# A change to a kernel

A Trainium2 kernel in raw Bass. Each change is traced through the code before it is run; then its result is given, and at the end why.

## The inputs

From the reference program:

~~~python
D_MODEL = 2048
BATCH = 1
SEQ = 256
DEPTH = 1
N_HEADS = 16
Q_LORA_RANK = 512
KV_LORA_RANK = 512
QK_NOPE_DIM = 128
QK_ROPE_DIM = 64
V_HEAD_DIM = 128
ROPE_THETA = 10000.0
ATTN_WIDTH = N_HEADS * V_HEAD_DIM
Q_BLOCK = 128
POOL_WIDTH = D_MODEL // 2
POOL_WINDOWS = (2, 4, 8, 16)
POOL_GROUPS = len(POOL_WINDOWS)
POOL_GROUP_DIM = POOL_WIDTH // POOL_GROUPS
N_MEM = 256
MEM_HEADS = 4
MEM_HEAD_DIM = D_MODEL // MEM_HEADS
D_FF = 5632
CONV_WIDTH = 3
EPS = 1e-6
IN_SIZES = (Q_LORA_RANK, KV_LORA_RANK, QK_ROPE_DIM, POOL_WIDTH, D_MODEL, D_MODEL)
D_IN = Q_LORA_RANK + KV_LORA_RANK + QK_ROPE_DIM + POOL_WIDTH + 2 * D_MODEL
kernel_name = "hybrid_mla_pool_memxattn_convffn"
_drawn_inputs = setup_inputs
def setup_inputs(seed: int = 0) -> dict:
    key = jax.random.key(seed)
    ks = iter(jax.random.split(key, 40))
    L = DEPTH
    def w(shape, fan_in):
        return jax.random.normal(next(ks), shape, jnp.float32) * fan_in ** -0.5
    def gain(shape):
        return 1.0 + 0.05 * jax.random.normal(next(ks), shape, jnp.float32)
    x = jax.random.normal(next(ks), (BATCH, SEQ, D_MODEL), jnp.float32)
    mem = jax.random.normal(next(ks), (BATCH, N_MEM, D_MODEL), jnp.float32)
    offset = jax.random.randint(next(ks), (BATCH, 1), 0, 4096, jnp.int32)
    positions = (offset + jnp.arange(SEQ, dtype=jnp.int32)[None, :]).astype(jnp.int32)
    return {
        "x": x,
        "mem": mem,
        "positions": positions,
        "g_mix_pre": gain((L, D_MODEL)),
        "w_in": w((L, D_MODEL, D_IN), D_MODEL),
        "g_q_a": gain((L, Q_LORA_RANK)),
        "w_q_b": w((L, Q_LORA_RANK, N_HEADS * (QK_NOPE_DIM + QK_ROPE_DIM)), Q_LORA_RANK),
        "g_kv_a": gain((L, KV_LORA_RANK)),
        "w_kv_b": w((L, KV_LORA_RANK, N_HEADS * (QK_NOPE_DIM + V_HEAD_DIM)), KV_LORA_RANK),
        "w_attn_br": w((L, ATTN_WIDTH, D_MODEL), ATTN_WIDTH),
        "w_pool_grp": w((L, POOL_GROUPS, POOL_GROUP_DIM, POOL_GROUP_DIM), POOL_GROUP_DIM),
        "pool_scale": gain((L, POOL_WIDTH)),
        "w_pool_br": w((L, POOL_WIDTH, D_MODEL), POOL_WIDTH),
        "w_mix_out": w((L, D_MODEL, D_MODEL), D_MODEL),
        "g_mix_post": gain((L, D_MODEL)),
        "g_mem_pre": gain((L, D_MODEL)),
        "g_mem_kv": gain((L, D_MODEL)),
        "w_mem_q": w((L, D_MODEL, D_MODEL), D_MODEL),
        "w_mem_kv": w((L, D_MODEL, 2 * D_MODEL), D_MODEL),
        "w_mem_o": w((L, D_MODEL, D_MODEL), D_MODEL),
        "g_mem_post": gain((L, D_MODEL)),
        "g_ffn_pre": gain((L, D_MODEL)),
        "w_ffn_in": w((L, D_MODEL, 2 * D_FF), D_MODEL),
        "conv_w": w((L, CONV_WIDTH, 2 * D_FF), CONV_WIDTH),
        "conv_b": 0.01 * jax.random.normal(next(ks), (L, 2 * D_FF), jnp.float32),
        "w_ffn_out": w((L, D_FF, D_MODEL), D_FF),
        "g_ffn_post": gain((L, D_MODEL)),
    }
def setup_inputs(seed=0):
    import zlib
    import numpy as np
    out = dict(_drawn_inputs(seed))
    spreads = {}
    factors = {'g_q_a': 7.245, 'g_kv_a': 4.976, 'conv_b': 7.934, 'pool_scale': 7.794}
    for name, (base, spread) in spreads.items():
        noise = np.random.default_rng([zlib.crc32(name.encode()), seed]).standard_normal(out[name].shape)
        drawn = base * np.exp(spread * noise) if base else spread * noise
        out[name] = __import__('jax').numpy.asarray(drawn.astype(out[name].dtype))
    for name, factor in factors.items():
        out[name] = (out[name] * factor).astype(out[name].dtype)
    return out
~~~

## The kernel

This version passes the check below. Parts that the changes do not touch are left out, as marked.

~~~python
from contextlib import ExitStack
import numpy as np
import concourse.bass as bass
from concourse import mybir
ALU = mybir.AluOpType
ACT = mybir.ActivationFunctionType
AX = mybir.AxisListType
F32 = mybir.dt.float32
F32R = mybir.dt.float32r
I32 = mybir.dt.int32
P = 128
NEG = -1.0e30
# ... lines 13 to 16 left out
AHEAD = 4
# ... lines 18 to 22 left out
def hybrid_layer(nc, a, out, x3_spill):
    S, D = a["x"].shape[1:]
    TT = S // P
    KD = D // P
    QL = a["w_q_b"].shape[1]
    KL = QL // P
    NH = 16
    NOPE, ROPE, VD = 128, 64, 128
    HALF = ROPE // 2
    PW = a["w_pool_br"].shape[1]
    KP = PW // P
    DFF = a["w_ffn_out"].shape[1]
    KF = DFF // P
    NC = 512
    ND = D // NC
    NF = DFF // NC
    QPAIR = 2 * (NOPE + ROPE)
    SCALE = float((NOPE + ROPE) ** -0.5)
    MHD = D // 4
    MSCALE = float(MHD ** -0.5)
    V_LAT = 0
    V_POOLIN = V_LAT + 2 * KD // 2
    V_KPE = V_POOLIN + 2 * KD // 2
    V_GRP = V_KPE + 4
    V_YP = V_GRP + 4
    V_ATT = V_YP + ND * KP // 2
    V_YA = V_ATT + NH // 2 * 12
    V_MIX = V_YA + ND * 8
    V_MKV = V_MIX + ND * 8
    V_MQ = V_MKV + 2 * ND * 8
    V_MO = V_MQ + ND * 8
# ... lines 54 to 62 stand in the diff
        plain = iter([(p, k, c) for c in range(2) for k in range(2 * groups, KF // 2)])
        return [next(forms if kind == "F" else plain) for kind in kinds]
    EACH = "FsFFsFsFFsF"
    PAIR0 = pair_units(0, G0, "s" * 17 + EACH * G0 + "s" * 3)
    PAIR1 = pair_units(1, G1, "F" + "s" * 4 + EACH[1:] + EACH * (G1 - 1) + "s" * 8)
    FOUT = PAIR0 + PAIR1
    NU = len(FOUT)
    START = (0, len(PAIR0), NU)
    FORM_END = [max(n for n in range(START[p], START[p + 1]) if FOUT[n][2] in FORMS) for p in range(2)]
    LEFT_END = [max(n for n in range(START[p], START[p + 1]) if FOUT[n][2] == 0) for p in range(2)]
    N_UNITS = V_FOUT + NU
    U_LAT, U_POOLIN, U_KPE, U_YP, U_ATT = 0, 2, 4, 5, 9
    U_YA = U_ATT + 3 * NH // 2
    U_MIX = U_YA + ND
    U_MKV = U_MIX + ND
    U_MQ = U_MKV + 2 * ND
    U_MO = U_MQ + ND
    U_FIN = U_MO + ND
    U_FOUT = U_FIN + 1
    T_X, T_Q, T_C, T_D, T_Y, T_O = 0, 8, 10, 12, 16, 20
    T_MRG = T_O + NH // 2
    T_MEM = T_MRG + 8
    T_X2 = T_MEM + 8
    T_MOUT = T_X2 + 8
    T_X3 = T_MOUT + 8
    A_SET, A_KPE, A_PAIR = 0, 2, 3
    A_MK = A_PAIR + 5 * NH // 2
    A_MQ = A_MK + 2 * ND
    N_X, N_Q, N_C, N_MEM, N_Y1, N_X2, N_Y2, N_X3, N_Y3 = range(9)
    G_MEM, G_MEMKV, G_FFN = 0, KD, 2 * KD
    G_Q, G_KV, G_POOL = 3 * KD, 3 * KD + KL, 3 * KD + 2 * KL
    NG = 3 * KD + 2 * KL + KP
    def rows(name):
        return a[name][0].rearrange("(k p) n -> p k n", p=P)
    w_in, w_qb, w_kvb = rows("w_in"), rows("w_q_b"), rows("w_kv_b")
# ... lines 98 to 106 left out
    def sem(name):
        return ctx.enter_context(nc.semaphore(name))
    raw = sb(ctx, "raw", [P, RAW_SLOTS, 2, 2 * NC])
    whi = sb(ctx, "whi", [P, AHEAD, 2 * NC], F32R)
    wlo = sb(ctx, "wlo", [P, AHEAD, 2 * NC], F32R)
# ... lines 112 to 223 left out
    w_loaded = [sem(f"w_loaded{s}") for s in range(RAW_SLOTS)]
    hi_done, lo_done, w_used = sem("hi_done"), sem("lo_done"), sem("w_used")
    acc0_ready = sem("acc0_ready")
    acc_out = [sem("acc0_out"), sem("acc1_out")]
    t_filled, t_hi, t_out = sem("t_filled"), sem("t_hi"), sem("t_out")
    at_filled, at_out = sem("at_filled"), sem("at_out")
    x_in = [sem(f"x_in{q}") for q in range(ND)]
    gm_in, g_in, c_in, pos_in = sem("gm_in"), sem("g_in"), sem("c_in"), sem("pos_in")
    ident_ok, consts_ok, pm_ok, pm_step = sem("ident_ok"), sem("consts_ok"), sem("pm_ok"), sem("pm_step")
    part_zero = sem("part_zero")
    sq_done, sum_done, var_done, std_done, rstd_done = (sem(n) for n in (
        "sq_done", "sum_done", "var_done", "std_done", "rstd_done"))
    rope_step, trig_ok, abs_ok, rope_ok, ang_ok = (sem(n) for n in (
        "rope_step", "trig_ok", "abs_ok", "rope_ok", "ang_ok"))
    s_filled, s_max, s_nmax, s_exp, s_rsum, s_norm = (sem(n) for n in (
        "s_filled", "s_max", "s_nmax", "s_exp", "s_rsum", "s_norm"))
    mp_ok, kpe_zero, kpe_copied = sem("mp_ok"), sem("kpe_zero"), sem("kpe_copied")
    mrg_mul, mrg_ok = sem("mrg_mul"), sem("mrg_ok")
    mem_in, x_again, gpost_in = sem("mem_in"), sem("x_again"), sem("gpost_in")
    y_gained, res_done = sem("y_gained"), sem("res_done")
    mv_ok, m_filled, m_max, m_nmax, m_exp, m_rsum, m_norm = (sem(n) for n in (
        "mv_ok", "m_filled", "m_max", "m_nmax", "m_exp", "m_rsum", "m_norm"))
    mpT_filled, mpT_out = sem("mpT_filled"), sem("mpT_out")
    spill, x3_in, stored = sem("spill"), sem("x3_in"), sem("stored")
    ga_filled, conv_step, gconv, uconv, gelu_ok, f_mul, f_hi, f_lo = (sem(n) for n in (
        "ga_filled", "conv_step", "gconv", "uconv", "gelu_ok", "f_mul", "f_hi", "f_lo"))
# ... lines 250 to 255 stand in the diff
    X3_FILL = ((0, 2), (0, 3))
    def x3_at(j, t):
        return 8 + X3_ORDER.index((j, t)) + 1
    def normed(n, t=TT - 1):
        return n + 1 + (t if n in (N_Y2, N_Y3) else 0) + (1 if n > N_Y2 else 0)
    def filled(f):
        return f + 1 if isinstance(f, int) and f < T_Y else f + 1 - 4
    def width(v):
        if V_KPE <= v < V_GRP:
            return 4 * ROPE
        if V_GRP <= v < V_YP:
            return 4 * P
        return 2 * NC
    def f32(ap):
        return ap.bitcast(F32)
    def kpe_halves(v):
        both = whi[:, v % AHEAD, 0:8 * ROPE].rearrange("p (k n) -> p k n", n=2 * ROPE)
        src = raw[:, (v // 2) % RAW_SLOTS, v % 2, 0:4 * ROPE].rearrange("p (k n) -> p k n", n=ROPE)
        return both[:, :, 0:ROPE], both[:, :, ROPE:2 * ROPE], src
    SQ = {}
    count = 0
    for n, parts in ((N_X, 8), (N_Q, 2), (N_C, 2), (N_MEM, 8), (N_Y1, 8), (N_X2, 8), (N_Y2, 8), (N_X3, 8), (N_Y3, 8)):
        SQ[n] = count
        count += parts
# ... lines 280 to 294 stand in the diff
    BLOCKS = []
    for n, u in enumerate(FOUT):
# ... lines 297 to 303 stand in the diff
    HOME, LANDED, FREE = {}, {}, {}
    for b in BLOCKS:
        h = min(range(2 * RAW_SLOTS), key=lambda i: holds[i] if isinstance(holds[i], int) else released_at(holds[i]))
        FREE[b] = ("low", V_FOUT + holds[h] + 1) if isinstance(holds[h], int) else released(holds[h])
# ... lines 308 to 320 stand in the diff
        def load(c, cs, src, n, kts=4):
            s = cs % RAW_SLOTS
            if not (isinstance(c, int) and c < RAW_SLOTS):
                sp.wait_ge(lo_done, 2 * c - 2 * RAW_SLOTS + 2)
            if n == NC:
                dst = raw[:, s, :, :].rearrange("p u (k n) -> p (u k) n", n=n)[:, 0:kts, :]
                sp.dma_start(dst, src).then_inc(w_loaded[s], 32)
            else:
                per = kts // 2
                for h in range(2):
                    dst = raw[:, s, h, 0:per * n].rearrange("p (k n) -> p k n", n=n)
                    sp.dma_start(dst, src[:, h * per:(h + 1) * per, :]).then_inc(w_loaded[s], 16)
        def x_quarter(q):
            sp.dma_start(bufX[:, :, q * NC:(q + 1) * NC], tok[:, :, q * NC:(q + 1) * NC]).then_inc(x_in[q], 16)
        def column(c, w, col, n=NC, kd=KD):
            for j in range(kd // 4):
                load(c + j, j, w[:, 4 * j:4 * j + 4, bass.ds(col, n)], n)
        for j, quarters in enumerate(((0,), (1, 2), (3,), ())):
            for q in quarters:
                x_quarter(q)
            load(j, j, w_in[:, 4 * j:4 * j + 4, C_Q:C_Q + NC], NC)
        for name, row, k in (("g_mem_pre", G_MEM, KD), ("g_mem_kv", G_MEMKV, KD), ("g_ffn_pre", G_FFN, KD),
                             ("g_q_a", G_Q, KL), ("g_kv_a", G_KV, KL), ("pool_scale", G_POOL, KP)):
            sp.dma_start(grow[row:row + k, :], a[name][0].rearrange("(k p) -> k p", p=P)).then_inc(g_in, 16)
        sp.dma_start(crow[:, 0:3, :], a["conv_w"][0].rearrange("c (f p) -> f c p", p=P)).then_inc(c_in, 16)
        sp.dma_start(crow[:, 3, :], a["conv_b"][0].rearrange("(f p) -> f p", p=P)).then_inc(c_in, 16)
        sp.dma_start(pos_i[:, :], a["positions"][0].rearrange("(t p) -> p t", p=P),
                     allow_slow_non_contiguous=True).then_inc(pos_in, 16)
        column(V_LAT // 2 + 4, w_in, C_Q + NC)
        for n in range(2):
            column(V_POOLIN // 2 + 4 * n, w_in, C_U + n * NC)
        for j in range(2):
            load(V_KPE // 2 + j, j, w_in[:, 8 * j:8 * j + 8, C_PE:C_PE + ROPE], ROPE, 8)
        for j in range(2):
            load(V_GRP // 2 + j, 2 + j, w_grp[:, 4 * j:4 * j + 4, :], 2 * P)
        with sp.Fori(0, ND // 2) as i:
            for m in range(2):
                for j in range(2):
                    load(V_YP // 2 + 4 * i + 2 * m + j, 2 * m + j,
                         rows("w_pool_br")[:, 4 * j:4 * j + 4, bass.ds(i * 2 * NC + m * NC, NC)], NC)
        with sp.Fori(0, NH // 4) as i:
            for m in range(2):
                c = V_ATT // 2 + 12 * i + 6 * m
                load(c, 6 * m, w_qb[:, :, bass.ds(i * 2 * QPAIR + m * QPAIR, QPAIR)], QPAIR)
                load(c + 1, 6 * m + 1, w_kvb[:, :, bass.ds(i * 2 * NC + m * NC, NC)], NC)
                for j in range(4):
                    load(c + 2 + j, 6 * m + 2 + j,
                         w_in[:, 4 * j:4 * j + 4, bass.ds(i * NC + (C_GA, C_GP)[m], NC)], NC)
        for name, v, n in (("w_attn_br", V_YA, ND), ("w_mix_out", V_MIX, ND), ("w_mem_kv", V_MKV, 2 * ND),
                           ("w_mem_q", V_MQ, ND), ("w_mem_o", V_MO, ND)):
            with sp.Fori(0, n) as i:
                column(v // 2 + 4 * i, rows(name), i * NC)
# ... lines 373 to 395 stand in the diff
            t, o = q % 2, slice(q // 2 * NC, (q // 2 + 1) * NC)
            sp.wait_ge(res_done, 16 + i + 1)
            sp.dma_start(outtok[:, t, o], y3[:, t, o]).then_inc(stored, 16)
        sp.wait_ge(stored, 16 * 8)
    @block.gpsimd
    def _(pool):
        pool.memset(ident[:, :], 0.0).then_inc(pm_step, 1)
        pool.wait_ge(pm_step, 1)
        pool.affine_select(out=ident[:, :], in_=ident[:, :], compare_op=ALU.not_equal, fill=1.0, base=0,
                           pattern=[[-1, P]], channel_multiplier=1).then_inc(ident_ok, 1)
        freq = np.float32(THETA) ** (-np.arange(0, ROPE, 2, dtype=np.float32) / np.float32(ROPE))
        for j in range(HALF):
            last = pool.memset(invf[:, j:j + 1], float(freq[j]))
        last.then_inc(consts_ok, 1)
        pool.memset(kpe[:, :, :], 0.0).then_inc(kpe_zero, 1)
        for g, w in enumerate(WINDOWS):
            pool.memset(pm1[:, g, :], 1.0 / w)
            last = pool.memset(pm0[:, g, w - 1:S], 1.0 / w)
            for t in range(w - 1):
                last = pool.memset(pm0[:, g, t:t + 1], 1.0 / (t + 1))
        last.then_inc(pm_step, 1)
        pool.wait_ge(pm_step, 2)
        n = 2
        for g, w in enumerate(WINDOWS):
            for pm, queries in ((pm0, S), (pm1, P)):
                pool.affine_select(out=pm[:, g, :], in_=pm[:, g, :], compare_op=ALU.is_ge, fill=0.0, base=0,
# ... lines 422 to 425 left out
                                   pattern=[[-1, queries]], channel_multiplier=1).then_inc(pm_step, 1)
                n += 1
                pool.wait_ge(pm_step, n)
                pool.tensor_tensor(pm[:, g, 0:P], pm[:, g, 0:P], ident[:, :], ALU.subtract).then_inc(pm_ok, 1)
        pool.memset(mask[:, :], 0.0).then_inc(mp_ok, 1)
        pool.wait_ge(mp_ok, 1)
        for b in (0, 2):
            last = pool.affine_select(out=mask[:, b * P:(b + 1) * P], in_=mask[:, b * P:(b + 1) * P],
                                      compare_op=ALU.is_ge, fill=NEG, base=0, pattern=[[-1, P]],
                                      channel_multiplier=1)
            last.then_inc(consts_ok, 1)
        with pool.Fori(0, ND) as i:
            for t in range(TT):
                pool.wait_ge(acc_out[t], U_ATT + 6 * i + 6)
                ya = bufY[:, t, bass.ds(i * NC, NC)]
                pool.tensor_tensor(ya, ya, gp_sb[:, t, :], ALU.mult).then_inc(mp_ok, 1)
        def post(n, y, gain, k, cols=ND):
            pool.wait_ge(gpost_in, 16 * (k + 1))
            for j in range(cols):
                for t in range(TT):
                    pool.wait_ge(sq_done, SQ[n] + 2 * j + t + 1)
                    ya = y[:, t, j * NC:(j + 1) * NC]
                    pool.tensor_tensor(ya, ya, gain[:, j * NC:(j + 1) * NC], ALU.mult).then_inc(y_gained, 1)
        post(N_Y1, bufY, gpost, 0)
        with pool.Fori(0, ND) as i:
            pool.wait_ge(acc_out[0], U_MQ + 1 + i)
# ... lines 452 to 457 stand in the diff
        def half(t, vs, lhs, kts, n, u, first, last):
            s = vs % AHEAD
            if first and not (isinstance(u, int) and u == 0):
                pe.wait_ge(acc_out[t], u)
            for kk, k in enumerate(kts):
                hi, lo = lhs(0, k)[:, t * P:(t + 1) * P], lhs(1, k)[:, t * P:(t + 1) * P]
                wh, wl = whi[:, s, kk * n:(kk + 1) * n], wlo[:, s, kk * n:(kk + 1) * n]
                f, l = first and kk == 0, last and kk == len(kts) - 1
                pe.matmul(acc[t][:, 0:n], hi, wh, start=f, stop=False)
                pe.matmul(acc[t][:, 0:n], hi, wl, start=False, stop=False)
                mm = pe.matmul(acc[t][:, 0:n], lo, wh, start=False, stop=l)
            return mm
        def unit(v, vs, lhs, kts, n, u, first, last):
            pe.wait_ge(lo_done, v + 1)
            mm = half(0, vs, lhs, kts, n, u, first, last)
            if last:
                mm.then_inc(acc0_ready, 1)
            half(1, vs, lhs, kts, n, u, first, last).then_inc(w_used, 1)
        def lhsA(part_, k):
            return actA[:, part_, k, :]
        def lhsB(part_, k):
            return actB[:, part_, k, :]
        def t_wait(f):
            if not (isinstance(f, int) and f < 2):
                pe.wait_ge(t_out, f - 1)
        def t_fill(f, fs, src, k, banks=tr):
            if banks is tr:
                t_wait(f)
            elif fs >= 4:
# ... lines 487 to 543 left out
        def kpe_unit(v):
            s = (V_KPE + v) % AHEAD
            pe.wait_ge(lo_done, V_KPE + v + 1)
# ... lines 547 to 570 left out
        for g in range(4):
            pe.wait_ge(lo_done, V_GRP + g + 1)
# ... lines 573 to 575 left out
            s = (V_GRP + g) % AHEAD
# ... lines 577 to 601 left out
        with pe.Fori(0, NH // 4) as i:
            for m in range(2):
                v, u, f = V_ATT + 24 * i + 12 * m, U_ATT + 6 * i + 3 * m, A_PAIR + 10 * i + 5 * m
                pair, fs = 2 * i + m, A_PAIR + 5 * m
                for k in range(12):
                    if k < 2:
                        unit(v + k, k, lambda h, kt: lat[:, h, kt, :], (2 * k, 2 * k + 1), QPAIR, u, k == 0, k == 1)
                    elif k < 4:
# ... lines 610 to 785 left out
        for k in range(4, 8):
            pe.wait_ge(lo_done, last_v + k + 1)
# ... lines 788 to 807 left out
        def turned(v, vs, m, k):
            pe.wait_ge(lo_done, v + 1)
            s = vs % AHEAD
# ... lines 811 to 838 left out
        for t in range(TT):
            for k in range(4):
                if t == 0:
                    pe.wait_ge(lo_done, V_FIN + k + 1)
# ... lines 843 to 847 left out
                if (t, k) in X3_FILL:
                    x3_fill(X3_FILL.index((t, k)) + 2)
# ... lines 850 to 856 left out
        def split3(dst, hi, lo, v, kk, first, last):
            wh, wl = whi[:, v % AHEAD, kk * NC:(kk + 1) * NC], wlo[:, v % AHEAD, kk * NC:(kk + 1) * NC]
            pe.matmul(dst, hi, wh, start=first, stop=False)
            pe.matmul(dst, hi, wl, start=False, stop=False)
            return pe.matmul(dst, lo, wh, start=False, stop=last)
        def plain(n, t, opens, closes):
            p, kp, c = FOUT[n]
            dst = bank[((B11, B12), (B21, B22))[t][c]]
            for kk in range(2):
                hi, lo = (gT[:, h, 2 * kp + kk, t * P:(t + 1) * P] for h in range(2))
                mm = split3(dst, hi, lo, V_FOUT + n, kk, opens and kk == 0, closes and kk == 1)
            return mm
        def formed(n, opens, closes):
            p, g, f = FOUT[n]
            dst = bank[{"w11": Q1, "w21": B11, "w22": B12, "f7": B21, "f4": Q5, "f6": Q6, "f5": Q7}[f]]
            for kk in range(2):
                if f == "w11":
                    hi, lo = (gT[:, h, 4 * g + kk, 0:P] for h in range(2))
                elif f == "w21":
                    hi, lo = (gT[:, h, 4 * g + 2 + kk, 0:P] for h in range(2))
                elif f == "f7":
                    hi, lo = (gT[:, h, 4 * g + 2 + kk, P:S] for h in range(2))
                else:
                    x = XS[{"f4": 0, "f6": 1, "f5": 2, "w22": 3}[f]]
                    hi, lo = (x[:, h, 2 * g + kk, :] for h in range(2))
                mm = split3(dst, hi, lo, V_FOUT + n, kk, opens and kk == 0, closes and kk == 1)
            return mm
        def banks_of(n):
            p, g, f = FOUT[n]
            if f in (0, 1):
                return ((B11, B21), (B12, B22))[f]
            return ({"w11": Q1, "w21": B11, "w22": B12, "f7": B21, "f4": Q5, "f6": Q6, "f5": Q7}[f],)
        FREED = {Q6: 1, Q7: 3, Q5: 4, B11: 5, B21: 6, B12: 7, B22: 8}
        def fout(p, to):
            span = range(START[p], START[p + 1])
            begin = {b: min(n for n in span if b in banks_of(n)) for b in range(8)}
            end = {b: max(n for n in span if b in banks_of(n)) for b in range(8)}
            for n in range(START[p], to):
# ... lines 895 to 903 stand in the diff
                for b in banks_of(n):
                    if p == 1 and begin[b] == n:
                        if b == Q1:
                            pe.wait_ge(q_copied, 1)
                        else:
                            pe.wait_ge(y_step, FREED[b])
                if FOUT[n][2] in FORMS:
                    b = banks_of(n)[0]
                    formed(n, begin[b] == n, end[b] == n).then_inc(w_used, 1)
                else:
                    for t, b in enumerate(banks_of(n)):
                        mm = plain(n, t, begin[b] == n, end[b] == n)
                    mm.then_inc(w_used, 1)
        pe.wait_ge(f_lo, 2 * NF - 2)
        pe.wait_ge(gconv, 2 * NF)
        fout(0, START[1])
        fout(1, NU - 4)
        for n in range(NU - 4, NU):
            pe.wait_ge(lo_done, V_FOUT + n + 1)
            mm = plain(n, 0, False, n == NU - 1)
        mm.then_inc(acc0_ready, 1)
        for n in range(NU - 4, NU):
            mm = plain(n, 1, False, n == NU - 1)
        mm.then_inc(w_used, 4)
    @block.scalar
    def _(act):
        def hi(v, vs):
# ... lines 931 to 935 left out
            if v >= AHEAD:
                act.wait_ge(w_used, v - AHEAD + 1)
# ... lines 938 to 942 left out
            act.activation(whi[:, vs % AHEAD, 0:w], raw[:, c, vs % 2, 0:w], ACT.Copy).then_inc(hi_done, 1)
        def hi_at(base, i, per, k):
            ks = base + k + AHEAD
# ... lines 946 to 954 left out
            act.activation(whi[:, ks % AHEAD, 0:w], raw[:, c, ks % 2, 0:w], ACT.Copy).then_inc(hi_done, 1)
# ... lines 956 to 1200 left out
        def last_head(k):
# ... lines 1202 to 1206 left out
            elif k != 6:
# ... lines 1208 to 1252 left out
        def ffn_turn(i, first):
            for k in range(16):
# ... lines 1255 to 1259 left out
                elif k % 8 == 7:
# ... lines 1261 to 1265 left out
                        act.activation(asum[:, m, 2 * b:2 * b + 2, :],
                                       psum[:, FIRST[m][b]:FIRST[m][b] + 2, 0:S], ACT.Copy).then_inc(half_out, 1)
                if first and k == 6:
                    root(N_X3)
                hi_at(V_FIN, i, 16, k)
                if first and k == 9:
                    act.wait_ge(r_filled, 1)
                    act.activation(rtok[:, :], acc[0][:, 0:S], ACT.Copy).then_inc(r_out, 1)
                if first and k == 6:
                    act.wait_ge(res_done, 16)
                    act.dma_start(x3_spill.rearrange("(t p) d -> p t d", p=P), bufX[:, :, :]).then_inc(spill, 16)
                if first and k in (2, 3):
                    x3_square(k + 2)
                if first and k == 4:
                    x3_square(6)
                    x3_square(7)
                if not first and k in (3, 6):
                    up_hi(i - 1, k // 4)
                if k == 13:
                    act.wait_ge(gconv, 2 * i + 2)
                    g = cg[:, :, :].rearrange("p f s -> p (f s)")
                    act.activation(g, g, ACT.Gelu_apprx_tanh).then_inc(gelu_ok, 1)
        ffn_turn(0, True)
        act.wait_ge(spill, 16)
        with act.Fori(1, NF) as i:
            ffn_turn(i, False)
# ... lines 1292 to 1299 stand in the diff
        def xs_split(f, j0, j1, nth):
            act.wait_ge(xs_full, nth)
            act.activation(XS[f][:, 0, j0:j1, :], XF[f][:, 1, j0:j1, :], ACT.Copy).then_inc(xs_hi, 1)
        def y_square(j, t, ready):
            act.wait_ge(y_step, ready)
            act.wait_ge(sq_done, SQ[N_Y3] + 2 * j + t)
            act.activation(dump[:, :], y3[:, t, j * NC:(j + 1) * NC], ACT.Square,
                           accum_out=part[:, N_Y3, t, j:j + 1]).then_inc(sq_done, 1)
        def q_copy(p):
            act.wait_ge(w_used, V_FOUT + FORM_END[p] + 1)
            act.activation(y3[:, 0, 2 * p * NC:(2 * p + 1) * NC], bank[Q1], ACT.Copy).then_inc(q_copied, 1)
        for n in range(NU):
            if n + AHEAD < NU:
                f_hi_of(n + AHEAD)
            if n in (3, 6):
                up_hi(NF - 1, n // 4)
            if n in (11, 12, 14, 15):
                i = (11, 12, 14, 15).index(n)
                xs_split((0, 2, 1, 3)[i], 0, 2 * G0, i + 1)
            if n == FORM_END[0] + 1:
                q_copy(0)
            if n == START[1] - 1:
                y_square(0, 0, 5)
                y_square(0, 1, 6)
            if n - START[1] in (3, 4, 5, 6):
                i = n - START[1] - 3
                xs_split((0, 2, 1, 3)[i], 2 * G0, 2 * G1, 5 + i)
# ... lines 1327 to 1329 left out
            if n == FORM_END[1] + 1:
                act.wait_ge(w_used, V_FOUT + FORM_END[1] + 1)
# ... lines 1332 to 1342 left out
    def _(dve):
        def lo(v, vs):
            c, w = (vs // 2) % RAW_SLOTS, width(vs)
            dve.wait_ge(hi_done, v + 1)
            if isinstance(v, int) and V_KPE <= v < V_GRP:
                his, los, src = kpe_halves(v)
                dve.tensor_tensor(los, src, f32(his), ALU.subtract).then_inc(lo_done, 1)
                return
            dve.tensor_tensor(wlo[:, vs % AHEAD, 0:w], raw[:, c, vs % 2, 0:w], f32(whi[:, vs % AHEAD, 0:w]),
                              ALU.subtract).then_inc(lo_done, 1)
        def lo_at(base, i, per, k):
            v = base + k + AHEAD + i * per
            if isinstance(v, int) and v >= N_UNITS:
                return
            lo(v, base + k + AHEAD if not isinstance(v, int) else v)
# ... lines 1358 to 1369 left out
        def norm(n, parts, width=D):
            dve.wait_ge(sq_done, SQ[n] + parts)
            dve.tensor_reduce(ssq[:, n, :], part[:, n, :, :], AX.X, ALU.add).then_inc(sum_done, 1)
            dve.wait_ge(sum_done, normed(n))
            dve.tensor_scalar(var[:, n, :], ssq[:, n, :], 1.0 / width, EPS, ALU.mult, ALU.add).then_inc(var_done, 1)
            dve.wait_ge(std_done, normed(n))
            dve.reciprocal(rstd[:, n, :], std[:, n, :]).then_inc(rstd_done, 1)
        def variance_of(n, t):
            o = slice(t, t + 1)
            dve.wait_ge(sq_done, SQ[n] + 6 + t + 1)
            dve.tensor_reduce(ssq[:, n, o], part[:, n, o, :], AX.X, ALU.add).then_inc(sum_done, 1)
            dve.wait_ge(sum_done, normed(n, t))
            dve.tensor_scalar(var[:, n, o], ssq[:, n, o], 1.0 / D, EPS, ALU.mult, ALU.add).then_inc(var_done, 1)
# ... lines 1383 to 1395 left out
        def rotate(xs, ys, first_step, rotations):
            if not isinstance(rotations, int):
                dve.wait_ge(rope_ok, rotations)
            for h, x in enumerate(xs):
# ... lines 1400 to 1404 left out
                last = dve.tensor_tensor(rope_part(h, 1), x1, sinT[:, :, :], ALU.mult)
            last.then_inc(rope_step, 1)
            dve.wait_ge(rope_step, first_step + 1)
            for h, y in enumerate(ys):
                y1, y2 = y[:, :, 0:HALF], y[:, :, HALF:ROPE]
                dve.tensor_tensor(y1, y1, rope_part(h, 0), ALU.subtract)
                last = dve.tensor_tensor(y2, y2, rope_part(h, 1), ALU.add)
            last.then_inc(rope_ok, 1)
# ... lines 1413 to 1423 left out
        for k in range(16):
# ... lines 1425 to 1429 left out
            if k == 14:
# ... lines 1431 to 1435 left out
                step(dve.tensor_scalar(turns[:, :, :], ang[:, :, :], float(1 / (2 * np.pi)), ROUND, ALU.mult, ALU.add))
                step(dve.tensor_scalar(turns[:, :, :], turns[:, :, :], ROUND, None, ALU.subtract))
                for c in (TWO_PI_A, TWO_PI_B, TWO_PI_C):
                    step(dve.scalar_tensor_tensor(out=ang[:, :, :], in0=turns[:, :, :], scalar=-c,
                                                  in1=ang[:, :, :], op0=ALU.mult, op1=ALU.add))
# ... lines 1441 to 1443 left out
                dve.tensor_scalar(turns[:, :, :], turns[:, :, :], float(np.pi / 2), None, ALU.add).then_inc(ang_ok, 1)
# ... lines 1445 to 1465 left out
        step(dve.tensor_tensor(kpe_in[:, :, :], kpe_two[:, :, 0:ROPE], kpe_two[:, :, ROPE:2 * ROPE], ALU.add))
# ... lines 1467 to 1473 left out
        with dve.Fori(0, NH // 4) as i:
            for m in range(2):
                u, pair = U_ATT + 6 * i + 3 * m, 2 * i + m
                def row_max(h):
                    n = 2 * pair + h
                    dve.wait_ge(s_filled, n + 1)
                    dve.tensor_tensor(prob[:, h, 0:P], sc[h][:, 0:P], mask[:, 0:P], ALU.add).then_inc(s_max, 1)
                    dve.tensor_tensor_reduce(prob[:, h, P:3 * P], sc[h][:, P:3 * P], mask[:, P:3 * P], 1.0, -3.0e38,
                                             ALU.add, ALU.max, smax[:, h, 1:2]).then_inc(s_max, 1)
# ... lines 1483 to 1520 left out
        def merge(n):
            def job(k):
                if k == 0:
                    for t in range(TT):
# ... lines 1525 to 1529 left out
                        dve.tensor_tensor(y, y, b, ALU.add).then_inc(mrg_ok, 1)
# ... lines 1531 to 1544 left out
        def residual(n, q, y, x, dst, gained):
            t, o = q % 2, slice(q // 2 * NC, (q // 2 + 1) * NC)
            dve.wait_ge(y_gained, gained + q + 1)
            dve.scalar_tensor_tensor(out=dst[:, t, o], in0=y[:, t, o], scalar=rstd[:, n, t:t + 1], in1=x[:, t, o],
                                     op0=ALU.mult, op1=ALU.add).then_inc(res_done, 1)
# ... lines 1550 to 1586 left out
        def last_head(k):
# ... lines 1588 to 1590 left out
            elif k != 6:
# ... lines 1592 to 1595 left out
        def x3_residual(j, t):
# ... lines 1597 to 1601 left out
            dve.scalar_tensor_tensor(out=bufX[:, t, o], in0=bufY[:, t, o], scalar=rstd[:, N_Y2, t:t + 1],
                                     in1=bufX[:, t, o], op0=ALU.mult, op1=ALU.add).then_inc(res_done, 1)
# ... lines 1604 to 1637 left out
        def conv(src, dst, col, first_step, done):
            tile = [(src[j], dst[:, j, :],
                     [ccol[:, c, bass.ds(col + j, 1)] for c in range(4)]) for j in range(2)]
            for x, y, w in tile:
                dve.tensor_scalar(y, x, w[2], w[3], ALU.mult, ALU.add).then_inc(conv_step, 1)
            for j, (x, y, w) in enumerate(tile):
                dve.wait_ge(conv_step, first_step + j + 1)
                dve.scalar_tensor_tensor(out=y[:, 1:S], in0=x[:, 0:S - 1], scalar=w[1], in1=y[:, 1:S],
                                         op0=ALU.mult, op1=ALU.add).then_inc(conv_step, 1)
            for j, (x, y, w) in enumerate(tile):
                dve.wait_ge(conv_step, first_step + j + 3)
                last = dve.scalar_tensor_tensor(out=y[:, 2:S], in0=x[:, 0:S - 2], scalar=w[0], in1=y[:, 2:S],
                                                op0=ALU.mult, op1=ALU.add)
            last.then_inc(done, 1)
        def halves(i, m, b):
# ... lines 1653 to 1655 left out
            dve.tensor_tensor(a, psum[:, FIRST[m][b]:FIRST[m][b] + 2, S:2 * S], a, ALU.add).then_inc(sum_step, 1)
# ... lines 1657 to 1684 left out
        def r_diag():
            dve.wait_ge(rstd_done, normed(N_X3))
            dve.memset(ones, 1.0).then_inc(rdiag_ok, 1)
            for t in range(TT):
                last = dve.tensor_scalar(rdiag[:, t, :], ident[:, :], rstd[:, N_X3, t:t + 1], None, ALU.mult)
            last.then_inc(rdiag_ok, 1)
        def ffn_turn(i, first):
            for k in range(16):
                if first and k == 1:
                    x3_residual(3, 0)
                    x3_residual(3, 1)
                if first and k == 4:
                    x3_split(6)
                    x3_split(7)
                if first and k == 6:
                    norm(N_X3, 8)
                lo_at(V_FIN, i, 16, k)
                if first and k == 7:
                    r_diag()
                if first and k in (9, 11):
                    b = k // 2 - 4
                    dve.wait_ge(ga_filled, b + 1)
                    conv([sc[b][:, j * S:(j + 1) * S] for j in range(2)], cg[:, 2 * b:2 * b + 2, :], 2 * b, 4 * b,
                         gconv)
                if not first:
                    up_job(i - 1, k)
                    gate_job(i, k)
        ffn_turn(0, True)
        dve.wait_ge(r_out, 1)
        with dve.Fori(1, NF) as i:
            ffn_turn(i, False)
        def f_lo_of(n):
            dve.wait_ge(hi_done, V_FOUT + n + 1)
            dve.tensor_tensor(wlo[:, n % AHEAD, :], form_at(FOUT[n]), f32(whi[:, n % AHEAD, :]),
# ... lines 1719 to 1736 stand in the diff
                    "p (i a k) s -> p a i k s", a=2, k=2)[:, a_]
            def s_(f, h):
                return XF[f][:, h, 2 * i0:2 * i1, :].rearrange("p (i k) s -> p i k s", k=2)
            done = 4 * batch
            if n == 0:
                dve.wait_ge(w_used, V_FOUT)
                dve.tensor_tensor(s_(0, 1), x(0, 0, 1), x(0, 1, 1), ALU.subtract)
                dve.tensor_tensor(s_(0, 0), x(1, 0, 1), x(1, 1, 1), ALU.subtract).then_inc(xs_step, 1)
            elif n == 1:
                dve.tensor_tensor(s_(2, 1), x(0, 0, 0), x(0, 0, 1), ALU.subtract)
                dve.tensor_tensor(s_(2, 0), x(1, 0, 0), x(1, 0, 1), ALU.subtract).then_inc(xs_step, 1)
            elif n == 2:
                dve.wait_ge(xs_step, done + 1)
                dve.tensor_tensor(s_(0, 1), s_(0, 1), s_(0, 0), ALU.add).then_inc(xs_full, 1)
                dve.wait_ge(xs_step, done + 2)
                dve.tensor_tensor(s_(2, 1), s_(2, 1), s_(2, 0), ALU.add).then_inc(xs_full, 1)
            elif n == 3:
                dve.wait_ge(xs_full, 4 * batch + 1)
                dve.tensor_tensor(s_(1, 1), s_(0, 1), x(0, 0, 0), ALU.subtract).then_inc(xs_step, 1)
            elif n == 4:
                dve.wait_ge(xs_step, done + 3)
                dve.tensor_tensor(s_(1, 1), s_(1, 1), x(1, 0, 0), ALU.subtract).then_inc(xs_full, 1)
            elif n == 5:
                dve.wait_ge(xs_full, 4 * batch + 3)
                dve.tensor_tensor(s_(3, 1), s_(1, 1), x(0, 1, 0), ALU.add).then_inc(xs_step, 1)
            elif n == 6:
                dve.wait_ge(xs_step, done + 4)
                dve.tensor_tensor(s_(3, 1), s_(3, 1), x(1, 1, 0), ALU.add).then_inc(xs_full, 1)
# ... lines 1765 to 1769 left out
        def combine(p, n):
            ya, yb = (y3[:, t, 2 * p * NC:(2 * p + 1) * NC] for t in range(TT))
            yc, ye = (y3[:, t, (2 * p + 1) * NC:(2 * p + 2) * NC] for t in range(TT))
            if n == 1:
                dve.wait_ge(q_copied, p + 1)
                op = dve.tensor_tensor(ye, bank[Q6], ya, ALU.add)
            elif n == 2:
                dve.wait_ge(y_step, 8 * p + 1)
                op = dve.tensor_tensor(yc, bank[Q5], ye, ALU.subtract)
            elif n == 3:
                op = dve.tensor_tensor(yb, bank[Q7], ye, ALU.add)
            elif n == 4:
                dve.wait_ge(y_step, 8 * p + 3)
                op = dve.tensor_tensor(ye, bank[Q5], yb, ALU.subtract)
            elif n == 5:
                dve.wait_ge(w_used, V_FOUT + max(LEFT_END[p], FORM_END[p]) + 1)
                op = dve.tensor_tensor(ya, bank[B11], ya, ALU.add)
            elif n == 6:
                op = dve.tensor_tensor(yb, bank[B21], yb, ALU.add)
            elif n == 7:
                if p == 0:
                    dve.wait_ge(w_used, V_FOUT + START[1])
                else:
                    dve.wait_ge(acc0_ready, U_FOUT + 1)
                op = dve.tensor_tensor(yc, bank[B12], yc, ALU.add)
            else:
                dve.wait_ge(w_used, V_FOUT + START[p + 1])
# ... lines 1797 to 1809 stand in the diff
            elif n < 15:
                xs_make(0, G0, n - 8, 0)
            if n in (12, 13, 15, 16):
                xs_make(0, G0, 7 + (12, 13, 15, 16).index(n), 0)
            if n in (FORM_END[0] + 1, FORM_END[0] + 2):
                for i in range(3):
                    combine(0, 3 * (n - FORM_END[0] - 1) + i + 1)
            if n == START[1]:
                combine(0, 7)
                combine(0, 8)
                xs_make(G0, G1, 0, 1)
                xs_make(G0, G1, 1, 1)
            if START[1] < n <= START[1] + 5:
                xs_make(G0, G1, n - START[1] + 1, 1)
            if START[1] + 3 < n <= START[1] + 7:
                xs_make(G0, G1, n - START[1] + 3, 1)
            if n in (FORM_END[1] + 1, FORM_END[1] + 2):
                for i in range(3):
                    combine(1, 3 * (n - FORM_END[1] - 1) + i + 1)
        dve.wait_ge(gpost_in, 16 * 3)
        dve.wait_ge(x3_in, 16)
        def out_gain(t):
            o = slice((ND - 1) * NC, ND * NC)
            dve.wait_ge(y_step, 8 + 7 + t)
            dve.tensor_tensor(bank[(B12, B22)[t]], y3[:, t, o], gpost3[:, o], ALU.mult).then_inc(acc_out[t], 1)
        def out_residual(j, t):
# ... lines 1836 to 1840 left out
            dve.scalar_tensor_tensor(out=y3[:, t, o], in0=bank[(B12, B22)[t]], scalar=rstd[:, N_Y3, t:t + 1],
                                     in1=x3[:, t, o], op0=ALU.mult, op1=ALU.add).then_inc(res_done, 1)
# ... lines 1843 to 1850 left out
_INS = ["x", "mem", "positions", "g_mix_pre", "w_in", "g_q_a", "w_q_b", "g_kv_a", "w_kv_b", "w_attn_br",
        "w_pool_grp", "pool_scale", "w_pool_br", "w_mix_out", "g_mix_post", "g_mem_pre", "g_mem_kv", "w_mem_q",
        "w_mem_kv", "w_mem_o", "g_mem_post", "g_ffn_pre", "w_ffn_in", "conv_w", "conv_b", "w_ffn_out", "g_ffn_post"]
# ... lines 1854 to 1868 left out
~~~

## The check

Each version is built for the chip and then run in the instruction-level simulator with its race detector on. The run must end, and the outputs must be finite and agree with the reference within bounds. A version can fail by a data race, a semaphore race, a deadlock, NaN or inf, wrong values, a read of memory that it has not written, or a refusal by the build. The simulator fills memory that was never written with NaN and refuses most reads of bytes that still belong to an earlier tile.

## Change 1, to the kernel above

~~~diff
--- before.py
+++ after.py
@@ -54,9 +54,9 @@
     V_FIN = V_MO + ND * 8
     V_FOUT = V_FIN + 2 * NF * 8
     G0, G1 = 3, 4
-    FORMS = ("w11", "w22", "f4", "w21", "f5", "f6", "f7")
-    BRINGS = {"w11": "w11", "w22": "w22", "f4": "w12", "w21": "w21"}
-    SUMS = ("f4", "f5", "f6", "f7")
+    FORMS = ("w22", "w11", "w21", "f5", "f4", "f6", "f7")
+    BRINGS = {"w11": "w11", "w22": "w22", "f5": "w12", "w21": "w21"}
+    F5_LEAD = 6
     SUM_LEAD = 6
     def pair_units(p, groups, kinds):
         forms = iter([(p, g, f) for g in range(groups) for f in FORMS])
@@ -250,6 +250,7 @@
     half_out, sum_step, rdiag_ok, r_filled, r_out = (sem(n) for n in (
         "half_out", "sum_step", "rdiag_ok", "r_filled", "r_out"))
     b_loaded = [sem(f"b_loaded{h}") for h in range(2 * RAW_SLOTS)]
+    w_added = {f: sem(f"{f}_added") for f in ("half6", "f4", "f5", "f6")}
     f_added, xs_step, xs_full, xs_hi, xs_lo, q_copied, y_step = (sem(n) for n in (
         "f_added", "xs_step", "xs_full", "xs_hi", "xs_lo", "q_copied", "y_step"))
     X3_ORDER = ((0, 0), (1, 0), (0, 1), (1, 1), (2, 0), (2, 1), (3, 0), (3, 1))
@@ -280,15 +281,13 @@
     XF = (xf12[:, 0], xf12[:, 1], xf34[:, 0], xf34[:, 1])
     XS = (xs12[:, 0], xs12[:, 1], xs34[:, 0], xs34[:, 1])
     B11, B21, B12, B22, Q1, Q6, Q5, Q7 = 0, 1, 4, 5, 2, 3, 6, 7
-    SUM_OF = {(u[0], u[1], u[2]): n for n, u in enumerate(sorted(
-        (u for u in FOUT if u[2] in SUMS), key=FOUT.index))}
+    SUM_OF = {u: n for n, u in enumerate(u for u in FOUT if u[2] == "f7")}
     def released(b):
         p, g, f = b
-        if f == "w11":
+        if f == "w22" and FOUT.index((p, g, "f7")) - SUM_LEAD >= FOUT.index((p, g, "f6")) - AHEAD:
             return "added", SUM_OF[p, g, "f7"] + 1
-        if f == "w22":
-            return "added", SUM_OF[p, g, "f6"] + 1
-        return "low", V_FOUT + FOUT.index((p, g, {"w12": "f5", "w21": "f7"}.get(f, f))) + 1
+        last = {"w11": "f4", "w12": "f5", "w22": "f6", "w21": "f7"}.get(f, f)
+        return "low", V_FOUT + FOUT.index((p, g, last)) + 1
     def released_at(b):
         kind, n = released(b)
         return n - V_FOUT - 1 if kind == "low" else FOUT.index(next(u for u in SUM_OF if SUM_OF[u] == n - 1)) - 2
@@ -297,7 +296,7 @@
         if n >= 4 and u[2] not in FORMS:
             BLOCKS.append((n, u))
         elif u[2] in BRINGS:
-            BLOCKS.append((n - 2 * (u[2] == "f4"), (u[0], u[1], BRINGS[u[2]])))
+            BLOCKS.append((n - F5_LEAD * (u[2] == "f5"), (u[0], u[1], BRINGS[u[2]])))
     BLOCKS = [b for _, b in sorted(BLOCKS, key=lambda nb: nb[0])]
     holds = list(range(4)) + [4 - 8, 5 - 8, 6 - 8, 7 - 8]
     loads = [0] * (2 * RAW_SLOTS)
@@ -308,13 +307,22 @@
         holds[h] = b
         loads[h] += 1
         HOME[b], LANDED[b] = h, 16 * loads[h]
+        for f in {"w11": ("f4",), "w12": ("f5",), "w22": ("half6", "f6")}.get(b[2], ()):
+            HOME[b[0], b[1], f] = h
     for n in range(4):
         HOME[FOUT[n]] = n
     def rawb(b):
         return raw[:, HOME[b] // 2, HOME[b] % 2, :]
     def form_at(u):
         p, g, f = u
-        return rawb((p, g, {"f4": "w11", "f6": "w11", "f5": "w12", "f7": "w21"}.get(f, f)))
+        return rawb((p, g, {"f4": "w11", "f6": "w22", "f5": "w12", "f7": "w21"}.get(f, f)))
+    w_out = rows("w_ffn_out")
+    def in_hbm(p, g, f):
+        if f == 0 or f == 1:
+            k, c = 2 * g, 2 * p + f
+        else:
+            k, c = 4 * g + 2 * (f in ("w21", "w22")), 2 * p + (f in ("w12", "w22"))
+        return w_out[:, k:k + 2, c * NC:(c + 1) * NC]
     block = ctx.enter_context(nc.Block())
     @block.sync
     def _(sp):
@@ -373,23 +381,16 @@
         with sp.Fori(0, NF) as i:
             for m in range(2):
                 column(V_FIN // 2 + 8 * i + 4 * m, rows("w_ffn_in"), i * NC + m * DFF)
-        w_out = rows("w_ffn_out")
         for j in range(2):
             k = 2 * FOUT[2 * j][1]
             load(V_FOUT // 2 + j, j, w_out[:, k:k + 4, 0:NC], NC)
         def block_load(b):
-            p, g, f = b
-            if f == 0 or f == 1:
-                k, c = 2 * g, 2 * p + f
-            else:
-                k, c = 4 * g + 2 * (f in ("w21", "w22")), 2 * p + (f in ("w12", "w22"))
             kind, n = FREE[b]
             if kind == "low":
                 sp.wait_ge(lo_done, n)
             else:
                 sp.wait_ge(f_added, n)
-            sp.dma_start(rawb(b).rearrange("p (k n) -> p k n", n=NC),
-                         w_out[:, k:k + 2, c * NC:(c + 1) * NC]).then_inc(b_loaded[HOME[b]], 16)
+            sp.dma_start(rawb(b).rearrange("p (k n) -> p k n", n=NC), in_hbm(*b)).then_inc(b_loaded[HOME[b]], 16)
         for b in BLOCKS:
             block_load(b)
         for i, q in enumerate((0, 2, 4, 6, 1, 3, 5, 7)):
@@ -452,6 +453,21 @@
             pool.wait_ge(acc_out[1], U_MQ + 1 + i)
             pool.tensor_copy(mv_sb, memv[:, :, bass.ds(i * NC, NC)]).then_inc(mv_ok, 1)
         post(N_Y2, bufY, gpost, 1, ND - 1)
+        def accumulate(to, what, f):
+            p, g = to[0:2]
+            pool.dma_start(rawb(to).rearrange("p (k n) -> p k n", n=NC), in_hbm(p, g, what),
+                           accum_op=ALU.add).then_inc(w_added[f], 16)
+        for n, (p, g, f) in enumerate(FOUT):
+            here, top, left = (p, g, "w22"), (p, g, "w12"), (p, g, "w11")
+            if f == "w11":
+                pool.wait_ge(lo_done, V_FOUT + FOUT.index((p, g, "w22")) + 1)
+                accumulate(here, "w12", "half6")
+                pool.wait_ge(lo_done, V_FOUT + n + 1)
+                accumulate(left, "w12", "f4")
+                pool.wait_ge(b_loaded[HOME[top]], LANDED[top])
+                accumulate(top, "w22", "f5")
+                pool.wait_ge(w_added["half6"], 16 * (p * G0 + g + 1))
+                accumulate(here, "w11", "f6")
         post(N_Y3, y3, gpost3, 2, ND - 1)
     @block.tensor
     def _(pe):
@@ -895,9 +911,8 @@
                 pe.wait_ge(lo_done, V_FOUT + n + 1)
                 if FOUT[n] == (0, (KF - 4) // 2, 0):
                     pe.wait_ge(f_lo, 2 * NF)
-                if FOUT[n] == (0, 0, "w11"):
+                if FOUT[n] == (0, 0, "w22"):
                     pe.wait_ge(uconv, 2 * NF)
-                if FOUT[n] == (0, 0, "w22"):
                     pe.wait_ge(xs_lo, 4)
                 if FOUT[n] == (1, G0, "w22"):
                     pe.wait_ge(xs_lo, 8)
@@ -1292,8 +1307,10 @@
         def f_hi_of(n):
             act.wait_ge(w_used, V_FOUT + n - AHEAD + 1)
             u = FOUT[n]
-            if u[2] in SUMS:
+            if u[2] == "f7":
                 act.wait_ge(f_added, SUM_OF[u] + 1)
+            elif u[2] in w_added:
+                act.wait_ge(w_added[u[2]], 16 * (u[0] * G0 + u[1] + 1))
             else:
                 act.wait_ge(b_loaded[HOME[u]], LANDED[u])
             act.activation(whi[:, n % AHEAD, :], form_at(u), ACT.Copy).then_inc(hi_done, 1)
@@ -1719,18 +1736,9 @@
                               ALU.subtract).then_inc(lo_done, 1)
         def f_add(n):
             p, g, f = FOUT[n]
-            w11, w12, w21, w22 = (rawb((p, g, b)) for b in ("w11", "w12", "w21", "w22"))
-            if f == "f4":
-                dve.wait_ge(b_loaded[HOME[p, g, "w12"]], LANDED[p, g, "w12"])
-                op = dve.tensor_tensor(w11, w11, w12, ALU.add)
-            elif f == "f5":
-                op = dve.tensor_tensor(w12, w12, w22, ALU.add)
-            elif f == "f6":
-                op = dve.tensor_tensor(w11, w11, w22, ALU.add)
-            else:
-                dve.wait_ge(f_added, SUM_OF[p, g, "f6"] + 1)
-                op = dve.tensor_tensor(w21, w21, w11, ALU.add)
-            op.then_inc(f_added, 1)
+            w21 = rawb((p, g, "w21"))
+            dve.wait_ge(w_added["f6"], 16 * (p * G0 + g + 1))
+            dve.tensor_tensor(w21, w21, rawb((p, g, "w22")), ALU.add).then_inc(f_added, 1)
         def xs_make(i0, i1, n, batch):
             def x(h, a_, t):
                 return f32(gT[:, h, 4 * i0:4 * i1, t * P:(t + 1) * P]).rearrange(
@@ -1797,13 +1805,10 @@
                 dve.wait_ge(y_step, 8 * p + 4)
                 op = dve.tensor_tensor(ye, bank[B22], ye, ALU.add)
             op.then_inc(y_step, 1)
-        for n in range(4, SUM_LEAD):
-            if FOUT[n][2] in SUMS:
-                f_add(n)
         for n in range(NU):
             if n + AHEAD < NU:
                 f_lo_of(n + AHEAD)
-            if n + SUM_LEAD < NU and FOUT[n + SUM_LEAD][2] in SUMS:
+            if n + SUM_LEAD < NU and FOUT[n + SUM_LEAD][2] == "f7":
                 f_add(n + SUM_LEAD)
             if n < 8:
                 up_job(NF - 1, n)
~~~

### Trace

Step 1. Hunks, in diff order.
- Constants: `FORMS` becomes w22, w11, w21, f5, f4, f6, f7. `BRINGS` attaches w12 to f5, and `F5_LEAD = 6` is added.
- Semaphores: `w_added` holds four new ones, half6, f4, f5 and f6.
- Release: `SUM_OF` now counts f7 only, and `released` changes the last user of raw blocks w11 and w22.
- `BLOCKS`: w12 is ordered six places before f5.
- Maps: `HOME` gains aliases, `form_at` of f6 reads the w22 block, and `in_hbm` is factored out.
- Sync: `block_load` uses `in_hbm`.
- Pool: accumulating DMAs go into raw blocks w22, w11 and w12, between `post(N_Y2)` and `post(N_Y3)`.
- PE: the `uconv` wait moves to (0,0,"w22"), which already has the `xs_lo` wait.
- ACT: `f_hi_of` waits on `w_added` for f4, f5 and f6.
- DVE: `f_add` handles f7 only, and the preliminary `f_add` loop is removed.

Step 2. Unit positions. `EACH = "FsFFsFsFFsF"` has 7 F and 4 s. `PAIR0` is 17 + 33 + 3 = 53 units, with 17 + 12 + 3 = 32 plain, matching 2 * (22 - 6) for KF = 44. Group (0,0) is w22 at 17, w11 at 19, w21 at 20, f5 at 22, f4 at 24, f6 at 25 and f7 at 27. `PAIR1` is 1 + 4 + 10 + 33 + 8 = 56 units, so `START = (0, 53, 109)`. Its first unit, 53, is now (1,0,"w22"). Under the old `FORMS` it was (1,0,"w11"). In pair 1's first group, w11 is 59, w21 60, f5 62, f4 64, f6 65 and f7 67. `FORM_END[0]` is 49, the f7 of group (0,2).

Step 3. Algebra of the sums. Before, f4 = w11+w12, f5 = w12+w22, f6 = w11+w12+w22 and f7 = w21+f6. Now the w22 block gets w12 and then w11 added, which equals f6. The w11 block gets w12 and the w12 block gets w22. `f_add` adds the w22 block, holding f6, into w21. `in_hbm` picks k = 4g+2 for w21 and w22 and column 2p+1 for w12 and w22, as the removed code did. The values agree.

Step 4. Are the accumulating DMAs legal and ordered? They issue from the Pool queue; the Trainium skill's DMA page ties accumulate to SWDGE and warns that nothing holds the bytes during the read-modify-write. `here` is first written after `lo_done` of unit w22, whose lo waited for its hi, so both raw readers are done. `left` waits for `lo_done` of w11. `top` waits for `b_loaded[HOME[top]]`. The second accumulate into `here` is preceded by `pool.wait_ge(w_added["half6"], 16 * (p * G0 + g + 1))`, the full count. Each access to the same bytes has a wait.

Step 5. Could two DMAs in flight fill one `w_added` count? For f4, group g+1's DMA follows `lo_done` of its w11, for example unit 30 after unit 24. Unit 24's hi waited for f4's 16, so the first has landed. For f5, 22 lies before 28; for f6, 25 lies before 28. half6 is waited on by Pool itself. Counts for pair 1 are 16 * (3+g+1), giving 64 to 112, and pair 0 gives 16 to 48. They are continuous.

Step 6. Release of raw blocks. For w22, index(f7)-6 = 21 and index(f6)-4 = 21, so the `>=` holds and release is by `f_added`. At DVE n = 21, `f_lo_of(25)` comes first and then `f_add(27)`, so f6's hi and lo precede the f7 add on the block. w11 is released by f4's lo, w12 by f5's lo and w21 by f7's lo; each is the last reader, and each follows the hi that waited for the accumulate. No early overwrite appears. Pool's wait on `b_loaded` for top cannot meet a later load's count, since that load needs f5's lo.

Step 7. Does w22 at unit 17 wait for something that comes too late? It waits for `xs_lo` 4. The last split is issued at DVE n = 16, behind `f_lo_of(20)`, whose hi needs `w_used` V_FOUT+17, that is unit 16 done. PE is at 17 with 16 done, so this proceeds. The `uconv` jobs run at n < 8. In pair 0, bank B12 is opened by plain unit 16 (c = 1), and unit 17 adds to it, with no `p == 1` wait.

Step 8. The same question at the first unit of pair 1. `banks_of(53)` for w22 is (B12,). The first c = 1 plain unit of pair 1 comes after the 14 c = 0 units, so `begin[B12]` = 53. The test `if p == 1 and begin[b] == n` is true, b is not Q1, and PE executes `pe.wait_ge(y_step, FREED[b])` with `FREED[B12]` = 7. Under the old order unit 53 used Q1 and waited only for `q_copied` 1.

Step 9. Who raises `y_step` to 7? The `combine` calls raise it. At DVE n = 50 calls 1 to 3 run and at n = 51 calls 4 to 6, so `y_step` is 6. Call 7 is under `if n == START[1]: combine(0, 7)`, in iteration n = 53. That iteration starts with `f_lo_of(57)`, because 57 < 109, and it executes `dve.wait_ge(hi_done, V_FOUT + n + 1)`, that is V_FOUT+58.

Step 10. Who raises `hi_done` to V_FOUT+58? Only `f_hi_of(57)` on ACT does, and it begins with `act.wait_ge(w_used, V_FOUT + n - AHEAD + 1)` = V_FOUT+54. Units 0 to 52 bring `w_used` to V_FOUT+53, consistent with `combine(0, 7)` itself waiting for `V_FOUT + START[1]`. The 54th comes from `formed(...).then_inc(w_used, 1)` of unit 53, which stands behind PE's `y_step` 7 wait.

Step 11. The cycle is therefore closed: PE unit 53 waits for `combine(0,7)`, DVE sits in `f_lo_of(57)` before it, ACT sits in `f_hi_of(57)`, and ACT needs unit 53. Can anything unseen break it? The `combine` calls of the DVE loop are printed, and the diff does not move call 7. ACT's `y_square` at n = 52 waits for `y_step` 5 and 6, which are met, so it neither helps nor hurts. The cycle depends on counts, not timing.

Step 12. Remaining places. The wait `(1, G0, "w22")` for `xs_lo` 8 lies beyond unit 53 and is not reached. The removed preliminary loop covered units 4 and 5, both plain, so it did nothing. The `HOME` aliases only add keys. The full slot assignment was not simulated; a shortage there would also show as a stall.

Step 13. Weighing. The accumulating DMAs, the riskiest-looking new accesses, are closed by full-count waits, and the sums are right. The bank-opening wait at unit 53 is met on every schedule and can never be satisfied. Pair 0 appears to run cleanly up to it. The forecast is a hang with PE, ACT and DVE waiting in a ring at the start of pair 1.

Verdict before the run: it deadlocks (chance of passing: 3 in 100).

### Result

The version deadlocked.

~~~text
DeadlockException: Deadlock detected!
simulate(): machine quiescent with 19 timeline(s) still parked — deadlock:
  Core 0: PE waits for DVE, DVE waits for ACT, ACT waits for PE.
  The program has branches, so an instruction said to be still to come may never run.
  Core 0: PE is stuck at I-5643 (Matmult, kernel.py:875): y_step (Sem197) is 6 and must be >= 7. DVE I-10512 (TensorTensor, kernel.py:1802) would add 1, but comes 1 instruction after I-10510, where DVE is stuck; 9 more instructions would add to it.
  Core 0: DVE is stuck at I-10510 (TensorTensor, kernel.py:1735): hi_done (Se
~~~

## Trying a fix

Steps 8 to 11 found this: the message's y_step 6 of 7, DVE stuck on hi_done in `f_lo_of(57)`, and ACT needing unit 53. The B12 drain must precede that wait; moving `combine(0, 7)` and its twin up keeps the new FORMS order.

~~~diff
--- before.py
+++ after.py
@@ -1807,4 +1807,7 @@
             op.then_inc(y_step, 1)
         for n in range(NU):
+            if n == START[1]:
+                combine(0, 7)
+                combine(0, 8)
             if n + AHEAD < NU:
                 f_lo_of(n + AHEAD)
@@ -1821,6 +1824,4 @@
                     combine(0, 3 * (n - FORM_END[0] - 1) + i + 1)
             if n == START[1]:
-                combine(0, 7)
-                combine(0, 8)
                 xs_make(G0, G1, 0, 1)
                 xs_make(G0, G1, 1, 1)
~~~

The moved calls need only `w_used` of V_FOUT+53, which unit 52 supplies, and `y_step` counts already raised. PE can then open B12, finish unit 53 and release ACT and DVE. The order of the combines and their waits stay as they were. The remaining risk lies in pair 1, which never ran: a raw block home that frees too late, or a race there. Its groups repeat the spacing of pair 0, so this risk looks small. Chance of passing: 86 in 100.

The patched version passed the check.

The run confirms that pair 1 gets past unit 53 and the kernel ends with right values; it was not run on a chip. The patch cures the fault. It gives up preparing unit 57's low part before `combine(0, 8)`. The forecast's "Its groups repeat the spacing of pair 0" fails for the first group: w22 to w11 is 53 to 59 there, against 17 to 19.

## Why change 1 failed

The deciding rule comes from the code: what opens a reused bank must not wait for a drain that is queued behind a lookahead step needing the opening unit. Before the change the first unit of pair 1 did not use B12, and w22 stood second among the forms of its group, at 59, after call 7 could run. The hang guide in the Trainium skill lists unsatisfiable semaphore waits as a cause of hangs, so a chip would hang too (not run).

The trace in hindsight. The forecast of the trace was right, and steps 8 to 10 decided it. Step 7 rested partly on left-out lines: the increments of `xs_lo` are not printed. Step 12 left the slot assignment unsimulated. The patched version keeps the changed `FORMS`, so it has that same assignment, and it ran through without a stall. It also keeps the accumulating DMAs of steps 4 to 6, so their waits hold in the simulator.

To carry over. When the order of work units changes, recompute which unit first opens each reused bank, and check that the release it waits for is not queued behind a lookahead step that needs that same unit, or a later one in the same queue, to finish.
